# A change to a kernel

A Trainium2 kernel in raw Bass. Each change is traced through the code before it is run; then its result is given, and at the end why.

## The inputs

From the reference program:

~~~python
D_MODEL = 1024
BATCH = 1
SEQ = 256
DEPTH = 1
N_MEM = 256
EPS = 1e-6
FOX_HEADS = 8
FOX_HEAD_DIM = 64
FOX_WIDTH = FOX_HEADS * FOX_HEAD_DIM
Q_BLOCK = 128
GDN_HEADS = 4
GDN_HEAD_DIM = 128
GDN_WIDTH = GDN_HEADS * GDN_HEAD_DIM
CONV_WIDTH = 4
CHUNK = 64
MIX_WIDTH = FOX_WIDTH + GDN_WIDTH
IN_PROJ_SIZES = (FOX_WIDTH, FOX_WIDTH, FOX_WIDTH, FOX_HEADS,
                 GDN_WIDTH, GDN_WIDTH, GDN_WIDTH, GDN_WIDTH, GDN_HEADS, GDN_HEADS)
IN_PROJ_WIDTH = sum(IN_PROJ_SIZES)
SPLIT_POINTS = tuple(np.cumsum(IN_PROJ_SIZES)[:-1].tolist())
MEM_HEADS = 4
MEM_HEAD_DIM = D_MODEL // MEM_HEADS
D_FF = 2816
FFN_RESIDUAL_WEIGHT = 0.5
CONV_WIDTH_2 = D_MODEL
CONV_TAPS = 31
DIFF_HEADS = 8
DIFF_HEAD_DIM = 64
DIFF_V_DIM = 2 * DIFF_HEAD_DIM
QK_WIDTH = DIFF_HEADS * 2 * DIFF_HEAD_DIM
ATTN_WIDTH = DIFF_HEADS * DIFF_V_DIM
ROPE_THETA = 500000.0
ROPE_DIM = DIFF_HEAD_DIM // 4
IN_SIZES = (CONV_WIDTH_2, CONV_WIDTH_2, QK_WIDTH, QK_WIDTH, ATTN_WIDTH, D_MODEL, D_MODEL)
def setup_inputs(seed=0):
    out = dict(first_inputs(seed))
    for name, value in second_inputs(seed + 1).items():
        if name != "x":
            out[name + "_2"] = value
    return out
def setup_inputs(seed=0):
    import zlib
    import numpy as np
    out = dict(_drawn_inputs(seed))
    spreads = {}
    factors = {'ffn1_post_norm': 3.338,
     'gdn_out_norm': 3.304,
     'mix_post_norm': 2.901,
     'mem_pre_norm': 3.858,
     'mem_kv_norm': 2.733,
     'mem_post_norm': 3.343,
     'ffn2_pre_norm': 4.346,
     'ffn2_post_norm': 6.842,
     'norm1_g_2': 6.874,
     'conv_dw_b_2': 64.0,
     'conv_ln_g_2': 43.695,
     'conv_ln_b_2': 64.0,
     'b_pw2_2': 64.0,
     'q_norm_g_2': 8.0,
     'k_norm_g_2': 8.0,
     'lambda_q1_2': 64.0,
     'lambda_k1_2': 64.0,
     'lambda_q2_2': 8.0,
     'lambda_k2_2': 8.0,
     'subln_g_2': 39.775,
     'norm2_g_2': 6.784,
     'router_bias_2': 8.0}
    for name, (base, spread) in spreads.items():
        noise = np.random.default_rng([zlib.crc32(name.encode()), seed]).standard_normal(out[name].shape)
        drawn = base * np.exp(spread * noise) if base else spread * noise
        out[name] = __import__('jax').numpy.asarray(drawn.astype(out[name].dtype))
    for name, factor in factors.items():
        out[name] = (out[name] * factor).astype(out[name].dtype)
    return out
~~~

## The kernel

This version passes the check below. Parts that the changes do not touch are left out, as marked.

~~~python
from contextlib import ExitStack
import math
import numpy as np
import concourse.bass as bass
from concourse import mybir
F32 = mybir.dt.float32
F32R = mybir.dt.float32r
I32 = mybir.dt.int32
ALU = mybir.AluOpType
ACT = mybir.ActivationFunctionType
AX = mybir.AxisListType
P = 128
D = 1024
DC = D // P
S = 256
T = S // P
EPS = 1e-6
D_FF = 2816
FB = 256
NF = D_FF // FB
N_EXP = 64
NS = 4
SLOT = DC * 512 + 2 * D
# ... lines 24 to 28 left out
ARENA = 16448
class Steps:
    def __init__(self, eng, own):
        self.eng, self.own, self.count = eng, own, {}
    def __call__(self, ins, sem=None):
        sem = self.own if sem is None else sem
# ... lines 35 to 39 left out
        self.eng, self.full, self.free, self.n = eng, full, free, 0
# ... lines 41 to 52 left out
class Banks:
    def __init__(self, eng, full, free, banks):
        self.eng, self.full, self.free, self.banks, self.n = eng, full, free, banks, 0
    def fill(self):
        if self.n >= len(self.banks):
            self.eng.wait_ge(self.free, self.n - len(self.banks) + 1)
        self.n += 1
        return self.banks[(self.n - 1) % len(self.banks)]
    def take(self):
        self.n += 1
        self.eng.wait_ge(self.full, self.n)
        return self.banks[(self.n - 1) % len(self.banks)]
# ... lines 65 to 79 left out
def program(nc, A, out, ctx):
# ... lines 81 to 90 left out
    h = sb("h", [P, T, D])
    xn = sb("xn", [P, T, D])
# ... lines 93 to 101 left out
    earlier = sb("earlier", [P, 8, 8])
    eps = sb("eps", [P, 1])
    eps4 = sb("eps4", [P, 1])
    stat = sb("stat", [P, 32])
    sm = sb("sm", [P, 528])
    gainb = [sb(f"gainb{i}", [P, D]) for i in range(2)]
    preg = sb("preg", [P, 5, DC])
    arena = sb("arena", [P, ARENA])
    ps = [ctx.enter_context(nc.psum_tensor(f"bank{i}", [P, 512], F32)) for i in range(8)]
    hybrid_gates = nc.dram_tensor("hybrid_gates", [2, P, T, D], F32).ap()
    def view(t, start, shape):
        v = t[:, start:start + int(np.prod(shape))]
        names = "abcd"[:len(shape)]
        if len(shape) > 1:
            v = v.rearrange(f"p ({' '.join(names)}) -> p {' '.join(names)}",
                            **{k: s for k, s in zip(names, shape)})
        return v
    def carve(start, *shape):
        end = start + int(np.prod(shape))
        assert end <= ARENA, (start, shape)
        return view(arena, start, shape), end
    def every(ap, *shape):
        for _ in shape:
# ... lines 125 to 131 left out
    v_step, a_step, g_step = sem("vector_step"), sem("scalar_step"), sem("gpsimd_step")
# ... lines 133 to 139 left out
    mod_full, mod_free = sem("mod_parts_full"), sem("mod_parts_set")
    MOD_BANKS = (4, 5, 6, 7)
    release = []
    handed = []
    passed = []
    class Pe:
        def __init__(self, eng):
# ... lines 147 to 152 stand in the diff
            self.eng.wait_ge(loaded[b % NS], 16 * LOADS * (b // NS + 1))
            return b % NS
        def get(self):
            self.sets += 1
# ... lines 157 to 160 left out
        def released(self):
            release.append((psum_full, self.q.n))
    class Vec:
# ... lines 164 to 169 left out
        def ask(self):
            self.eng.sem_inc(scalar_in, 1)
        def answer(self):
            self.outs += 1
            self.eng.wait_ge(scalar_out, self.outs)
        def hand(self):
            b = self.q.take()
            handed.append((b, self.q.n))
            return b
        def pass_on(self, n):
            for _ in range(n):
                self.q.n += 1
                passed.append(((self.q.n - 1) % 8, self.q.n))
# ... lines 183 to 196 left out
    class Act:
        def __init__(self, eng):
            self.eng, self.do = eng, Steps(eng, a_step)
            self.mods = Banks(eng, mod_full, mod_free, MOD_BANKS)
# ... lines 201 to 205 left out
        def put(self):
            self.eng.sem_inc(scalar_out, 1)
# ... lines 208 to 214 left out
        def bank(self):
            self.hands += 1
            return ps[handed[self.hands - 1][0]]
        def hand(self):
            self.hands += 1
            return handed[self.hands - 1]
        def full(self, hand):
            self.eng.wait_ge(psum_full, hand[1])
            return ps[hand[0]]
        def root_table(self):
            self.do(self.eng.activation(stat[:, 30:31], eps[:], ACT.Sqrt))
    def act_norm(a, src):
        for t in range(T):
# ... lines 228 to 230 left out
            a.do(a.eng.activation(xn[:, t], src[:, t], ACT.Square, accum_out=stat[:, t:t + 1]))
            a.do(a.eng.activation(stat[:, 2 + t:3 + t], stat[:, t:t + 1], ACT.Sqrt, bias=eps[:],
                                  scale=1.0 / D))
            a.put()
        while a.between:
            a.between.pop(0)()
    def vec_norm_tile(v, src, t):
        v.answer()
        v.do(v.eng.reciprocal(stat[:, 4 + t:5 + t], stat[:, 2 + t:3 + t]))
        v.do(v.eng.tensor_scalar(xn[:, t], src[:, t], stat[:, 4 + t:5 + t], None, ALU.mult))
    def vec_norm(v, src):
        for t in range(T):
            vec_norm_tile(v, src, t)
            v.feed()
    BY_TILE = ((0, 0), (0, 1), (1, 0), (1, 1))
    BY_HALF = ((0, 0), (1, 0), (0, 1), (1, 1))
    def act_bank_norm(a, bank, weight, order):
        part = {1.0: eps, 0.5: eps4}[weight]
        scale = 1.0 / (D * weight * weight)
        for t, n in order:
            a.do(a.eng.activation(xn[:, t, n * 512:(n + 1) * 512], bank(t, n)[:], ACT.Square,
                                  accum_out=stat[:, 8 + 2 * t + n:9 + 2 * t + n]))
            if n == 0:
                a.do(a.eng.activation(stat[:, 12 + t:13 + t], stat[:, 8 + 2 * t:9 + 2 * t],
                                      ACT.Identity, bias=part[:], scale=scale))
            else:
# ... lines 257 to 275 stand in the diff
            b = v.q.take()
            if gain is None:
                v.do(v.eng.tensor_copy(dst[:, c:c + 2, :], view(ps[b], 0, (2, S))), psum_free)
            else:
                for k in range(2):
# ... lines 281 to 285 left out
    def vec_to_features_shared(v, dst, chunks, gain=None, shift=None):
        for c in range(0, chunks, 2):
# ... lines 288 to 291 left out
            if gain is None:
                ins = v.eng.tensor_copy(dst[:, c:c + 2, :], view(ps[b], 0, (2, S)))
            else:
                for k in range(2):
                    one = slice(c + k, c + k + 1)
                    more = (None, ALU.mult) if shift is None else \
# ... lines 298 to 303 left out
    def act_to_features(a, dst, chunks, gain=None, shift=None):
        for c in range(2, chunks, 4):
            b = a.take()
            if gain is None:
                a.eng.activation(dst[:, c:c + 2, :], view(ps[b], 0, (2, S)), ACT.Copy)\
                 .then_inc(psum_free, 1)
            else:
                for k in range(2):
                    one = slice(c + k, c + k + 1)
                    how, more = (ACT.Copy, {}) if shift is None else \
# ... lines 314 to 316 left out
                ins.then_inc(psum_free, 1)
    def pe_tiles_to_features(pe, src, chunks):
        banks = [pe.q.fill() for _ in range(0, chunks, 2)]
        full = pe.q.n
# ... lines 321 to 330 stand in the diff
            for k in range(2):
                for t in range(T):
                    ins = pe.eng.transpose(ps[b][:, k * S + t * P:k * S + (t + 1) * P],
                                           src(c + k, t), ident[:])
# ... lines 335 to 338 left out
    def pe_tokens(pe, lhs, n=512, bias=None):
        w = wide[pe.slot()]
        for t in range(T):
            b = pe.q.fill()
            for c in range(DC):
                ins = pe.eng.matmul(ps[b][:, 0:n], lhs[:, c, t * P:(t + 1) * P], w[:, c, 0:n],
                                    start=c == 0, stop=c == DC - 1 and bias is None)
            if bias is not None:
# ... lines 347 to 356 left out
                                        w[:, c, (f + k) * P:(f + k + 1) * P], rhs[:, c, :],
                                        start=c == 0, stop=c == DC - 1)
            ins.then_inc(psum_full, 1)
        pe.released()
# ... lines 361 to 373 stand in the diff
        a.root_table()
        act_bank_norm(a, lambda t, n: a.full(got[2 * n + t]), 1.0, BY_HALF)
    def weight(name):
        w = A[name]
# ... lines 378 to 381 left out
    class Sp:
        def __init__(self, eng):
            self.eng, self.block = eng, 0
        def load(self, parts):
# ... lines 386 to 390 left out
            assert len(pairs) == LOADS
# ... lines 392 to 397 left out
    ff_sg, ff_end = carve(0, 2, S)
    ff_tmp, ff_end = carve(ff_end, 2, S)
    addr = {t: nc.lookup_mloc(x).addr for t, x in (("arena", arena), ("xn", xn), ("xT", xT))}
    def parts_at(name, where, start, *shape):
        return nc.alloc_sbuf_tensor_at(name, [P, *shape], F32R, offset=addr[where] + 4 * start)
    ff_h = [parts_at(f"hidden_{x}", "arena", ff_end + i * 4 * S, 2, 2, S)
            for i, x in enumerate(("high", "low"))]
    ff_end += 8 * S
    PIECE = 8 * S
    ff_w = [[parts_at(f"w{p}_{x}", "arena", ff_end + (2 * p + i) * PIECE,
                      *((DC, 2, P) if p < 2 else (2, D)))
             for i, x in enumerate(("high", "low"))] for p in range(3)]
    assert ff_end + 6 * PIECE <= ARENA
    last_down = [parts_at(f"last_w2_{x}", "arena", ff_end + i * PIECE, 2, D)
                 for i, x in enumerate(("high", "low"))]
    x_high = parts_at("x_high", "xn", 0, DC, S)
    x_low = parts_at("x_low", "xT", 0, DC, S)
    PAIRS = ((0, 0), (0, 1), (1, 0))
    ff_bank = lambda t, n: ps[2 * t + n]
# ... lines 417 to 420 left out
    def ff_sems(tag):
        return [sem(f"{tag}_{x}") for x in ("gu_full", "silu_set", "hidden_set", "down_done")]
    def ff_weight_sems(tag):
        return [[sem(f"{tag}_{x}{p}") for p in range(3)] for x in ("high_set", "low_set")]
# ... lines 425 to 427 left out
    def act_cut_x(a, gain):
        got = [a.hand() for _ in range(DC // 2)]
        for k, hand in enumerate(got):
            bank = a.full(hand if k < 2 else got[-1] if k == 2 else hand)
            bank = ps[hand[0]]
            for m in range(2):
                c = 2 * k + m
                ins = a.eng.activation(x_high[:, c, :], bank[:, m * S:(m + 1) * S], ACT.Copy,
                                       scale=gain[:, c:c + 1])
            ins.then_inc(x_high_set, 1)
    def vec_cut_x(v, gain):
        for k in range(DC // 2):
            b = v.hand()
# ... lines 441 to 448 left out
    def pe_ff(pe, tag, n):
        gu_full, _, hidden_set, down_done = ff_sems(tag)
        _, low_set = ff_weight_sems(tag)
        assert pe.q.n % 8 == 4
        def second(a, j, first, last):
# ... lines 454 to 456 left out
            order = [(f, t) for f in range(2) for t in range(T)]
            for f, t in sorted(order, key=lambda x: x[1]) if last else order:
                for i, (w, x) in enumerate(PAIRS):
                    for m in range(2):
                        ins = pe.eng.matmul(
                            ff_bank(t, m)[:], ff_h[x][:, a % 2, f, t * P:(t + 1) * P],
# ... lines 463 to 465 left out
                if f == 1 and (last or t == T - 1):
                    ins.then_inc(down_done, 1)
        for a, j in rounds(pe.eng, n, PEEL):
# ... lines 469 to 471 left out
            for f in range(2):
                pe.eng.wait_ge(low_set[f], b + 1)
                bank = ps[4 + 2 * (a % 2) + f]
                for k in range(2):
                    for c in range(DC):
                        if a == f == k == c % 2 == 0:
                            pe.get()
                        for i, (w, x) in enumerate(PAIRS):
                            ins = pe.eng.matmul(bank[:, k * S:(k + 1) * S],
# ... lines 481 to 502 left out
    def act_ff(ac, tag, n, base):
        gu_full, silu_set, hidden_set, down_done = ff_sems(tag)
        high_set, _ = ff_weight_sems(tag)
# ... lines 506 to 511 left out
        for a, j in rounds(ac.eng, n, PEEL):
# ... lines 513 to 524 left out
            if 1 <= a < n - 1:
                ac.eng.wait_ge(down_done, b)
# ... lines 527 to 529 left out
    def vec_ff(v, tag, n, base):
        _, silu_set, hidden_set, down_done = ff_sems(tag)
# ... lines 532 to 538 left out
        for a, j in rounds(v.eng, n, PEEL):
            b = a + NS * j
            if a >= PEEL:
                v.eng.wait_ge(down_done, b - 1)
            for f in range(2):
# ... lines 544 to 548 left out
                v.eng.wait_ge(hidden_step, steps + 1)
                v.eng.tensor_copy(high, hid).then_inc(hidden_step, 1)
                v.eng.wait_ge(hidden_step, steps + 2)
                v.eng.tensor_tensor(low, hid, high.bitcast(F32), ALU.subtract)\
                 .then_inc(hidden_set, 1)
# ... lines 554 to 560 stand in the diff
        down_done = ff_sems(tag)[3]
        def pe_part(pe):
            base.append(pe.block)
            pe_tiles_to_features(pe, strided(xn), DC)
            pe_ff(pe, tag, NF)
            pe_mods(pe, (scale, shift))
        def vec_part(v):
            if first:
                v.ask()
                v.ask()
            vec_norm(v, h)
            if first:
                vec_cut_first(v, tag, base[0], 0)
                v.eng.wait_ge(gains_loaded, 16 * PRE_GAINS)
            vec_cut_x(v, preg[:, gain_at])
# ... lines 576 to 582 stand in the diff
            if first:
                act_cut_first(a, tag, base[0], 0)
                a.eng.wait_ge(gains_loaded, 16 * PRE_GAINS)
            act_cut_x(a, preg[:, gain_at])
            if first:
                act_cut_first(a, tag, base[0], 1)
            act_ff(a, tag, NF, base[0])
# ... lines 590 to 592 left out
            def bank(t, n):
                a.eng.wait_ge(down_done, NF + t)
                return ff_bank(t, n)
            act_bank_norm(a, bank, 0.5, BY_TILE)
# ... lines 597 to 600 left out
        def sp_part(sp):
# ... lines 602 to 604 left out
            for i in range(NF):
                at = slice(i * FB, (i + 1) * FB)
                if first and i == 0:
                    for k, w in enumerate((wg, wu)):
                        sp.eng.dma_start(wide[0][:, :, k * FB:(k + 1) * FB], w[:, :, at])\
                          .then_inc(first_gu_loaded, 16)
                    sp.load(lambda s: [(down[s][:, 0], wd[0, :, 0]),
                                       (down[s][:, 1, 0:512], wd[0, :, 1, 0:512]),
                                       (down[s][:, 1, 512:D], wd[0, :, 1, 512:D])])
                    continue
                sp.load(lambda s: [(wide[s][:, :, 0:FB], wg[:, :, at]),
                                   (wide[s][:, :, FB:2 * FB], wu[:, :, at]),
# ... lines 617 to 624 left out
    params.append((cT[:], A["c_2"][0].rearrange("(p c) -> p c", c=DC)))
# ... lines 626 to 633 left out
    params.append((ada_bias[:], A["b_ada_2"][0].rearrange("(j p c) -> p j c", j=6, c=DC)))
    params.extend((ada_gain[:, i], A[n][0].rearrange("(p c) -> p c", c=DC))
                  for i, n in enumerate(("norm1_g_2", "norm2_g_2")))
    mod_parts = view(arena, 13348, (2, D))
    mod_rows = nc.dram_tensor("modulation_rows", [2, GROUPS4, 2, D], F32).ap()
# ... lines 639 to 649 left out
            ins.then_inc(full, 1)
            yield
    def pe_mods(pe, which):
        pe.eng.wait_ge(c_set, 1)
# ... lines 654 to 660 stand in the diff
                b = a.mods.take()
                a.do(a.eng.activation(mod_parts[:, k // 2, k % 2 * 512:k % 2 * 512 + 512],
                                      ps[b][:], ACT.Copy), mod_free)
            return evict
        a.between = [one(k) for k in range(4)]
    def pool_mod_columns(eng, block):
        eng.wait_ge(mod_free, 4 * (block + 1))
# ... lines 668 to 677 left out
        both = modT[:, 2 * block:2 * block + 2]
# ... lines 679 to 685 left out
    def sp_mod(sp, which):
        for n in range(2):
            sp.project("w_ada_2", which * D + n * 512)
    gain_order = [n for s, n in zip("ABCD", (
        "ffn1_post_norm", "mix_post_norm", "mem_post_norm", "ffn2_post_norm")) if s in STAGES]
    STAGE_PARTS = {"A": dense("ffn1", 0, True, SCALE1, SHIFT1),
                   "D": dense("ffn2", 4, False, SCALE2, SHIFT2)}
    FH, FD = 8, 64
    GH, GD, CH = 4, 128, 64
# ... lines 695 to 702 left out
    def mixer():
# ... lines 704 to 722 left out
        tiles = [view(tail[3], D, (FH, P)), view(tail[1], 0, (FH, S))]
        softT = [view(tail[2], 0, (FH, P)), view(tail[0], 0, (2 * FH, P))]
        Mb = view(tail[2], D, (T, GH, P))
# ... lines 726 to 728 left out
        mix = xn
# ... lines 730 to 742 left out
        nF = xn[0:FH, 0, 512:512 + S]
# ... lines 744 to 792 left out
        def pe_part(pe):
            mm, tr, wait = pe.eng.matmul, pe.eng.transpose, pe.eng.wait_ge
            assert pe.q.n % 8 == 4
            pe_tiles_to_features(pe, strided(xn), DC)
# ... lines 797 to 800 left out
            def features(w, f):
# ... lines 802 to 807 left out
                if f:
                    release.append((act_full, to_act.n))
            def tokens(w, t):
# ... lines 811 to 815 left out
                if t:
                    release.append((act_full, to_act.n))
# ... lines 818 to 831 left out
            def key_products(rhs):
                for t in range(T):
                    b = to_vec.fill()
                    for hd in range(GH):
                        at = slice(t * P, (t + 1) * P)
                        ins = mm(ps[b][:, hd * P:(hd + 1) * P], kT[:, hd, at], rhs[:, hd, at],
                                 start=True, stop=True)
                    ins.then_inc(vec_full, 1)
            def scores(t):
                kw = (t + 1) * P
                for heads in bank_heads(t, FH):
                    b = to_vec.fill()
                    for k, hd in enumerate(heads):
                        r = slice(FD * (hd % 2), FD * (hd % 2 + 1))
# ... lines 846 to 851 left out
            def soft_to_keys(t, i):
                def go():
                    wait(exps_set, t + 1)
                    b = to_act.fill()
                    for n, (hd, k) in enumerate(soft_blocks[t][i:i + 4]):
                        ins = tr(ps[b][:, n * P:(n + 1) * P], tiles[t][:, hd, k * P:(k + 1) * P],
# ... lines 858 to 889 left out
            release.append((vec_full, to_vec.n))
# ... lines 891 to 992 left out
            for n in range(chunks):
                t, r0 = n // 2, CH * (n % 2)
                r = slice(r0, r0 + CH)
                at = slice(t * P + r0, t * P + r0 + CH)
# ... lines 997 to 1001 left out
                if n:
# ... lines 1003 to 1006 left out
                    for hd in range(GH):
                        mm(ps[read][r, hd * P:(hd + 1) * P], qdT[:, hd, at], state[:, hd, :],
# ... lines 1009 to 1012 left out
                if grown is not None:
# ... lines 1014 to 1023 left out
            w = [wide[pe.slot()] for _ in range(2)]
            banks = [pe.q.fill() for _ in range(4)]
            def product(half):
                for n in range(2):
                    for t in range(T):
                        for c in range(4 * half, 4 * half + 4):
                            ins = mm(ps[banks[2 * n + t]][:], xT[:, c, t * P:(t + 1) * P],
# ... lines 1031 to 1034 left out
                    if half:
                        release.append((psum_full, pe.q.n - 2 * (1 - n)))
            product(0)
            rows = [to_vec.fill() for _ in range(2)]
# ... lines 1039 to 1043 left out
                    if t and k % 2:
                        ins.then_inc(vec_full, 1)
            wait(gdn_features, 2)
            product(1)
            to_vec.emptied()
# ... lines 1049 to 1057 stand in the diff
            done = [0]
            def convolve(pair):
                wait(padded_set, pair + 1)
                for i in range(4):
                    for c in (2 * pair, 2 * pair + 1):
# ... lines 1063 to 1127 left out
            do(e.reciprocal(rr, ss))
# ... lines 1129 to 1159 left out
            for t in range(T):
                kw = (t + 1) * P
                for heads in bank_heads(t, FH):
                    b = mine.take()
                    of = slice(heads[0], heads[-1] + 1, 2)
                    do(tt(tiles[t][:, of, :], view(ps[b], 0, (len(heads), kw)),
                          along(Fq[:, t, of], kw), ALU.add), vec_free)
                diag = tiles[t][:, :, t * P:kw]
                do(tt(diag, diag, every(causal[:], FH), ALU.add))
                do(e.tensor_reduce(mx[:, t], tiles[t], AX.X, ALU.max))
# ... lines 1170 to 1173 left out
            def fox_values(t):
                if t == 0:
                    wait(exps_set, 2)
                    do(e.reciprocal(rden, den))
# ... lines 1178 to 1201 left out
            for n in range(chunks):
                t, r0 = n // 2, CH * (n % 2)
                r = slice(r0, r0 + CH)
# ... lines 1205 to 1223 left out
            do(e.reciprocal(orr, oss))
            for t in range(T):
                do(tt(o[:, t], o[:, t], along(orr[:, t], P), ALU.mult))
                do(tt(mix[:, t, 512:1024].rearrange("p (h d) -> p h d", h=GH), o[:, t],
                      gz[:, t].rearrange("p (h d) -> p h d", h=GH), ALU.mult))
                e.sem_inc(mixed, 1)
            for k in range(2):
# ... lines 1231 to 1237 stand in the diff
            act_to_features(a, xT, DC, preg[:, 1])
            mine = Banks(a.eng, act_full, act_free, ACT_BANKS)
            wait(gates_set, RAW)
            do(f(beta, raw[:, :, 8:12], ACT.Sigmoid))
# ... lines 1242 to 1251 left out
            def conv_part(part):
                wait(conv_set, part + 1)
                at = conv[:, 4 * part:4 * part + 4, :]
                do(f(at, at, ACT.Silu))
# ... lines 1256 to 1287 left out
            def fox_exps(t):
                wait(max_set, t + 1)
                for hd in range(FH):
                    do(f(tiles[t][:, hd, :], tiles[t][:, hd, :], ACT.Exp,
# ... lines 1292 to 1325 left out
    def memory():
        MH, HC = 4, 2
# ... lines 1328 to 1331 left out
        val, e = carve(e, T, D)
# ... lines 1333 to 1337 left out
        def mem_rows():
            flat = ring[mem_block[0] % NS][:]
            return view(flat, 0, (T, D)), view(flat, T * D, (T, D))
        mem_set, mem_ready = sem("mem_set"), sem("mem_scales_set")
        SQUARES, NORMED, FEATURES = 1, 2, 3
        def pe_transposes(pe, to):
            left = list(range(0, DC, 2))
            def bank():
                if not mem_block:
                    mem_block.append(pe.block)
                    pe.slot()
                    pe.eng.wait_ge(mem_set, NORMED)
                src = strided(mem_rows()[1])
                c = left.pop(0)
                b = to.fill()
                for k in range(2):
                    for t in range(T):
                        ins = pe.eng.transpose(ps[b][:, k * S + t * P:k * S + (t + 1) * P],
                                               src(c + k, t), ident[:])
                ins.then_inc(to.full, 1)
                if not left:
                    release.append((to.full, to.n))
            return bank
        def vec_scale(v):
            v.eng.wait_ge(mem_set, SQUARES)
            v.do(v.eng.reciprocal(stat[:, 24:26], stat[:, 22:24]))
            v.eng.sem_inc(mem_ready, 1)
        def act_squares(a):
            rows, normed = mem_rows()
            a.eng.wait_ge(loaded[mem_block[0] % NS], 16 * LOADS * (mem_block[0] // NS + 1))
            for t in range(T):
                a.do(a.eng.activation(normed[:, t], rows[:, t], ACT.Square,
                                      accum_out=stat[:, 20 + t:21 + t]))
            a.do(a.eng.activation(stat[:, 22:24], stat[:, 20:22], ACT.Sqrt, bias=eps[:],
                                  scale=1.0 / D))
            a.eng.sem_inc(mem_set, 1)
        def act_scale(a):
            rows, normed = mem_rows()
            a.eng.wait_ge(mem_ready, 1)
            for t in range(T):
                a.do(a.eng.activation(normed[:, t], rows[:, t], ACT.Copy,
                                      scale=stat[:, 24 + t:25 + t]))
# ... lines 1380 to 1388 left out
        def sp_rows(sp):
            src = A["mem"].rearrange("b (t p) d -> p (b t) d", p=P)
            sp.load(lambda s: [(view(ring[s][:], 0, (T, D))[:, t, a:b], src[:, t, a:b])
                               for t, a, b in ((0, 0, D), (1, 0, 512), (1, 512, D))])
        def pe_part(pe):
            mm, tr = pe.eng.matmul, pe.eng.transpose
            pe.eng.wait_ge(mem_set, FEATURES)
            for _ in range(2):
                pe_features(pe, memT)
            pe_tokens(pe, memT)
            pe_tiles_to_features(pe, strided(xn), DC)
            w = wide[pe.slot()]
            mine = len(release)
            release.append(None)
# ... lines 1403 to 1410 left out
            for _ in range(2):
                pe_features(pe, xT)
            pe.get()
            for t in range(T):
                for hd in range(0, MH, 2):
                    b = pe.q.fill()
                    for k in range(2):
                        for c in range(HC):
                            at = (hd + k) * HC + c
                            ins = mm(ps[b][:, k * S:(k + 1) * S], qT[:, at, t * P:(t + 1) * P],
                                     kT[:, at, :], start=c == 0, stop=c == HC - 1)
# ... lines 1422 to 1446 left out
        def vec_part(v):
            e, do = v.eng, v.do
            vec_norm(v, h)
# ... lines 1450 to 1463 left out
            scale = (MH / D) ** 0.5
# ... lines 1465 to 1471 left out
            v.ask()
            for t in range(T):
                v.answer()
                do(e.reciprocal(den[:, t], den[:, t]))
# ... lines 1476 to 1484 left out
                            "p h m q -> p (h m) q"), view(ps[b], 0, (4, P))), psum_free)
            v.feed()
            take(oT, 4)
            v.leave_out(LEFT_OUT)
# ... lines 1489 to 1495 stand in the diff
            for t in range(T):
                for hd in range(MH):
                    a.do(a.eng.activation(soft[:, t, hd, :], soft[:, t, hd, :], ACT.Exp,
                                          bias=mx[:, t, hd:hd + 1],
                                          accum_out=den[:, t, hd:hd + 1]))
                a.put()
# ... lines 1502 to 1517 left out
    BIAS0 = ARENA - D
    bias_rows, _ = carve(BIAS0, D)
# ... lines 1520 to 1522 left out
    def vec_gated_product(v, bank, gate, banks_done):
        def gated(t, n):
            at = slice(n * 512, (n + 1) * 512)
            v.do(v.eng.tensor_tensor(xn[:, t, at], bank(t, n)[:], gate[:, at], ALU.mult))
# ... lines 1527 to 1529 left out
        for t in range(T):
            v.eng.wait_ge(banks_done, 2 + t)
            gated(t, 1)
            v.do(v.eng.tensor_tensor(h[:, t], h[:, t], xn[:, t], ALU.add))
            v.ask()
    def hybrid():
        TAPS, MAPS, HD, HEADS = 31, 16, 64, 8
# ... lines 1537 to 1541 left out
        val, e = carve(e, T, D)
# ... lines 1543 to 1545 left out
        assert e <= BIAS0
        kT0 = qk_T0 + HEADS * S
        sq = view(arena, kT0, (T, MAPS, HD))
        rot_a, rot_b = (view(arena, kT0 + i * 512, (2 * T, MAPS, 8)) for i in range(2))
        tap_rows = arena[0:TAPS + 3, qk0 + 2048:qk0 + 2048 + D]
        tiles = [view(arena, 0, (MAPS, P)), view(arena, qk0, (MAPS, S))]
        softT = xT[:].rearrange("p c s -> p (c s)").rearrange("p (b q) -> p b q", q=P)
        y_attn = view(arena, qk_T0, (T, D))
        gate_attn = view(arena, kT0, (T, D))
        gate_conv = view(arena, 0, (T, D))
        gate1 = gainb[0][:]
        gate_parts = xn[:, 0].rearrange("p (n k) -> p n k", n=2)
        scratch = [xn[:, 1], view(arena, qk0, (D,))]
        gate_stored, gate_back = sem("hybrid_gate_stored"), sem("hybrid_gate_back")
        convT = xn
# ... lines 1561 to 1605 left out
        def pe_part(pe):
            mm, tr = pe.eng.matmul, pe.eng.transpose
            assert pe.q.n % 8 == 4, pe.q.n
            pe_tiles_to_features(pe, strided(xn), DC)
# ... lines 1610 to 1614 left out
            def features(to):
# ... lines 1616 to 1624 left out
                release.append((to.full, to.n))
            def tokens(to, w, lhs, t, bias=None):
                b = to.fill()
                for c in range(DC):
                    ins = mm(ps[b][:], lhs[:, c, t * P:(t + 1) * P], w[:, c, :], start=c == 0,
                             stop=c == DC - 1 and bias is None)
                if bias is not None:
                    ins = mm(ps[b][:], bias[0], bias[1], start=False, stop=True)
                ins.then_inc(to.full, 1)
            def projected(to):
# ... lines 1635 to 1637 left out
                release.append((to.full, to.n))
# ... lines 1639 to 1654 left out
            def scores(t):
                kw = (t + 1) * P
                for maps in bank_heads(t, MAPS):
                    b = to_vec.fill()
                    for k, m in enumerate(maps):
                        r = slice(HD * (m % 2), HD * (m % 2 + 1))
# ... lines 1661 to 1664 left out
            def soft_to_keys(t):
                wait(soft_set, t + 1)
                blocks = [(hd, k) for hd in range(HEADS) for k in range(t + 1)]
                for i in range(0, len(blocks), 4):
                    b = to_vec.fill()
                    for n, (hd, k) in enumerate(blocks[i:i + 4]):
                        ins = tr(ps[b][:, n * P:(n + 1) * P],
                                 tiles[t][:, 2 * hd, k * P:(k + 1) * P], ident[:])
# ... lines 1673 to 1701 left out
            for _ in range(4):
                projected(to_act)
            conv_to_tokens(0)
            for _ in range(2):
                projected(to_act)
            conv_to_tokens(1)
            for _ in range(2):
# ... lines 1709 to 1718 left out
            for _ in pe_mod_parts(pe, act_full, to_act.fill):
                release.append((act_full, to_act.n))
# ... lines 1721 to 1733 left out
            w = [wide[pe.slot()] for _ in range(2)]
# ... lines 1735 to 1741 left out
            release.append((vec_full, to_vec.n))
            y_features(0)
            tokens(to_vec, w[1], acc, 1, bias[1])
            release.append((vec_full, to_vec.n))
            w = [wide[pe.slot()] for _ in range(2)]
            for t in range(T):
# ... lines 1748 to 1751 left out
                for n in range(2):
                    tokens(to_vec, w[n], xT, t)
                    if t:
                        release.append((vec_full, to_vec.n))
            assert pe.q.n % 8 == 0, pe.q.n
            to_act.emptied()
            ring_left.append((vec_free, to_vec.n))
        def vec_part(v):
# ... lines 1760 to 1762 left out
            vec_norm(v, h)
# ... lines 1764 to 1777 left out
            for bits in (2.0 ** -5, 2.0 ** -15, None):
                part = float(np.float32(left)) if bits is None else round(left / bits) * bits
# ... lines 1780 to 1788 left out
            v.ask()
            do(e.memset(u[:, :, 0:TAPS - 1], 0.0))
            v.answer()
# ... lines 1792 to 1824 left out
            for i in range(2):
                at = slice(i * T, (i + 1) * T)
                do(tt(sq, qk[:, at], qk[:, at], ALU.mult))
                do(e.tensor_reduce(ss[:, at], sq, AX.X, ALU.add))
            v.ask()
            wait(convT_set, 4)
            do(tt(mean, sums[:, :, 0], sums[:, :, 1], ALU.add))
            do(ts(mean, mean, -1.0 / D, None, ALU.mult))
            v.ask()
            v.answer()
            do(e.reciprocal(ss, ss))
# ... lines 1836 to 1848 left out
            v.answer()
            do(e.reciprocal(var, var))
# ... lines 1851 to 1859 left out
            for t in range(T):
                for maps in bank_heads(t, MAPS):
                    b = mine.take()
                    dst = tiles[t][:, maps[0]:maps[-1] + 1:2, :]
                    got = view(ps[b], 0, (len(maps), (t + 1) * P))
                    if t:
                        do(cp(dst[:, :, 0:P], got[:, :, 0:P]))
                    do(tt(dst[:, :, t * P:], got[:, :, t * P:], every(causal[:], len(maps)),
                          ALU.add), vec_free)
                do(e.tensor_reduce(mx[:, t], tiles[t], AX.X, ALU.max))
                do(ts(mx[:, t], mx[:, t], -HD ** -0.5, None, ALU.mult))
                v.ask()
            def weigh(t):
                kw = (t + 1) * P
                do(e.reciprocal(den[:, t], den[:, t]))
                do(ts(den[:, t, 1::2], den[:, t, 1::2], lam[:, 2:3], None, ALU.mult))
                do(tt(tiles[t], tiles[t], along(den[:, t], kw), ALU.mult))
                do(tt(tiles[t][:, 0::2, :], tiles[t][:, 0::2, :], tiles[t][:, 1::2, :], ALU.add))
# ... lines 1878 to 1884 left out
            def attended(t):
                for c in range(0, D, 512):
# ... lines 1887 to 1891 left out
                v.ask()
            def sub_norm(t):
                v.answer()
                do(e.reciprocal(oss[:, t], oss[:, t]))
# ... lines 1896 to 1900 left out
            def conv_part(t, n):
                at = slice(n * 512, (n + 1) * 512)
                b = mine.take()
                do(tt(xn[:, t, at], ps[b][:], gate_conv[:, t, at], ALU.mult), vec_free)
            def merged(t):
                do(tt(y_attn[:, t], y_attn[:, t], xn[:, t], ALU.add))
# ... lines 1907 to 1911 left out
            v.answer()
            weigh(0)
            keys(0)
            v.ask()
            attended(0)
            v.answer()
# ... lines 1918 to 1931 left out
            def product(t):
                for n in range(2):
                    at = slice(n * 512, (n + 1) * 512)
                    b = mine.take()
                    do(tt(xn[:, t, at], ps[b][:], gate1[:, at], ALU.mult), vec_free)
                do(tt(h[:, t], h[:, t], xn[:, t], ALU.add))
                v.ask()
# ... lines 1939 to 1944 left out
        def act_part(a):
# ... lines 1946 to 1951 left out
            a.put()
# ... lines 1953 to 1985 left out
            a.put()
# ... lines 1987 to 1992 left out
            do(f(var, var, ACT.Sqrt, bias=eps[:], scale=1.0 / D))
            a.put()
# ... lines 1995 to 2012 left out
            def exps(t):
                a.get()
                for m in range(MAPS):
                    do(f(tiles[t][:, m, :], tiles[t][:, m, :], ACT.Exp, scale=HD ** -0.5,
                         bias=mx[:, t, m:m + 1], accum_out=den[:, t, m:m + 1]))
                a.put()
# ... lines 2019 to 2032 left out
            a.put()
            a.get()
            do(f(oss[:, 1], oss[:, 1], ACT.Sqrt, bias=eps[:], scale=1.0 / P))
            a.put()
# ... lines 2037 to 2040 left out
        gate_scratch = view(arena, kT0 + 1024, (D,))
        def sp_part(sp):
            for lo in (0, D, 512, D + 512, *range(2 * D, 6 * D, 512)):
                sp.project("w_in_2", lo)
            sp_mod(sp, GATE1)
            for lo in range(6 * D, 7 * D, 512):
# ... lines 2047 to 2054 left out
    def experts():
        GROUPS, PER, TOP_GROUPS, SCALE = 8, 8, 4, 2.5
        SEATS, LANES, STEPS = 32, 4, 32
# ... lines 2058 to 2060 left out
        def rounded(name, start, *shape):
            n = int(np.prod(shape))
            assert start + n <= ARENA
            return parts_at(name, "arena", start, *shape), start + n
# ... lines 2065 to 2096 left out
        assert e <= BIAS0
        ties, x = carve(tables0, N_EXP)
        order, x = carve(x, N_EXP)
# ... lines 2100 to 2107 left out
        assert x <= tables0 + 2 * D
# ... lines 2109 to 2117 left out
        packed = [x[:].rearrange("p a b -> p (a b)").rearrange("p (c n) -> p c n", c=DC)
                  for x in (xn, xT)]
# ... lines 2120 to 2138 left out
        PIECE_C = DC // 4
# ... lines 2140 to 2157 left out
        def pe_part(pe):
            mm, tr, wait = pe.eng.matmul, pe.eng.transpose, pe.eng.wait_ge
            for _ in pe_mod_parts(pe, psum_full, pe.q.fill):
# ... lines 2161 to 2163 left out
            pe_tiles_to_features(pe, strided(xn), DC)
# ... lines 2165 to 2182 left out
            base.append(pe.block)
            s = pe.slot()
            def shared_gu(f, k):
                for c in range(DC):
                    at = slice((2 * k + f) * P, (2 * k + f + 1) * P)
                    ins = mm(ps[4 + f][:, k * S:(k + 1) * S], wide[s][:, c, at], xT[:, c, :],
# ... lines 2189 to 2198 left out
            def pick(q, k):
                bank = ps[6 + k % 2]
                for n in range(2):
                    c = 2 * k + n
                    for t in range(T):
                        for x, part in enumerate((tok_high, tok_low)):
                            ins = mm(bank[:, n * 256:(n + 1) * 256], part[:, t, c, :],
# ... lines 2206 to 2224 left out
            few = slice(0, N_EXP)
# ... lines 2226 to 2237 left out
            mm(ps[7][few, 200:202], order[few], number[few, N_EXP:N_EXP + 2], start=True, stop=True)
# ... lines 2239 to 2255 left out
            for t in range(T):
                at = slice(t * P, (t + 1) * P)
                mm(ps[6][:, at], turnT[few, at], now, start=True, stop=False)
                mm(ps[6][:, at], ones[few], shift, start=False, stop=True)
                ins = mm(ps[6][:, S + t * P:S + (t + 1) * P], gatesT[few, at], now, start=True,
# ... lines 2261 to 2266 left out
            release.append((shared_done, 1))
# ... lines 2268 to 2276 left out
            for i in range(STEPS):
# ... lines 2278 to 2281 left out
                for part in range(4):
                    wait(gu_in[part], 16 * LANES * (i + 1))
                    for c in range(PIECE_C * part, PIECE_C * (part + 1)):
                        for g, s in enumerate(lanes):
                            at = half * P + g * SEATS
                            ins = mm(ps[4 + half][SEATS * g:SEATS * (g + 1), :],
                                     packed[q % 2][:, c, at:at + SEATS], wide[s][:, c, :],
# ... lines 2289 to 2306 left out
                for n in range(2):
                    if more:
                        wait(packed_set, 4 * (q + 1) + 2 * half + n + 1)
                    for j in range(2):
                        for g, s in enumerate(lanes):
                            r = slice(SEATS * g, SEATS * (g + 1))
# ... lines 2313 to 2326 left out
        def vec_part(v):
# ... lines 2328 to 2429 left out
            def choose(q):
                at = slice(2 * LANES * q, 2 * LANES * (q + 1))
# ... lines 2432 to 2503 left out
        def sp_part(sp):
# ... lines 2505 to 2514 left out
            def piece(g, x, k, **how):
                at = slice(PIECE_C * k, PIECE_C * (k + 1))
# ... lines 2517 to 2553 left out
    def _(eng):
        pe = Pe(eng)
        eng.wait_ge(consts, 1)
        for i, (pe_part, _, _, _) in enumerate(stages):
# ... lines 2558 to 2562 left out
    def _(eng):
# ... lines 2564 to 2566 left out
        for i, (_, vec_part, _, _) in enumerate(stages):
# ... lines 2568 to 2572 left out
    def _(eng):
# ... lines 2574 to 2577 left out
        for i, (_, _, act_part, _) in enumerate(stages):
# ... lines 2579 to 2588 left out
    def _(eng):
# ... lines 2590 to 2643 left out
    def _(eng):
        sp = Sp(eng)
        eng.dma_start(h[:], A["x"].rearrange("b (t p) d -> p (b t) d", p=P)).then_inc(x_loaded, 16)
        for _, _, _, sp_part in stages:
# ... lines 2648 to 2661 left out
~~~

## The check

Each version is built for the chip and then run in the instruction-level simulator with its race detector on. The run must end, and the outputs must be finite and agree with the reference within bounds. A version can fail by a data race, a semaphore race, a deadlock, NaN or inf, wrong values, a read of memory that it has not written, or a refusal by the build. The simulator fills memory that was never written with NaN and refuses most reads of bytes that still belong to an earlier tile.

## Change 1, to the kernel above

~~~diff
--- before.py
+++ after.py
@@ -147,6 +147,7 @@
             self.eng, self.q = eng, Queue(eng, psum_full, psum_free)
             self.mods = Banks(eng, mod_full, mod_free, MOD_BANKS)
             self.block = self.sets = 0
+            self.mods_before = None
         def slot(self):
             b = self.block
             self.block += 1
@@ -257,19 +258,18 @@
                 a.do(a.eng.activation(stat[:, 14 + t:15 + t], stat[:, 9 + 2 * t:10 + 2 * t],
                                       ACT.Sqrt, bias=stat[:, 12 + t:13 + t], scale=scale))
                 a.put()
-    def vec_residual(v, bank):
+    def vec_residual(v, bank, start, order):
         g = v.gain()
-        for t in range(T):
-            tiles = [bank(t, n) for n in range(2)]
-            v.answer()
-            v.do(v.eng.reciprocal(stat[:, 16 + t:17 + t], stat[:, 14 + t:15 + t]))
-            for n in range(2):
-                at = slice(n * 512, (n + 1) * 512)
-                v.do(v.eng.scalar_tensor_tensor(xn[:, t, at], tiles[n][:],
-                                                stat[:, 16 + t:17 + t], g[:, at],
-                                                ALU.mult, ALU.mult))
-            v.do(v.eng.tensor_tensor(h[:, t], h[:, t], xn[:, t], ALU.add))
-            v.ask()
+        scaled = view(arena, start, (T, D))
+        for t, n in order:
+            at = slice(n * 512, (n + 1) * 512)
+            v.do(v.eng.tensor_tensor(scaled[:, t, at], bank(t, n)[:], g[:, at], ALU.mult))
+            if n:
+                v.answer()
+                v.do(v.eng.reciprocal(stat[:, 16 + t:17 + t], stat[:, 14 + t:15 + t]))
+                v.do(v.eng.scalar_tensor_tensor(h[:, t], scaled[:, t], stat[:, 16 + t:17 + t],
+                                                h[:, t], ALU.mult, ALU.add))
+                v.ask()
         v.eng.sem_inc(gain_used, 1)
     def vec_to_features(v, dst, chunks, gain=None, tell=True):
         for c in range(0, chunks, 2):
@@ -321,10 +321,14 @@
         for t in range(T):
             pe.get()
             for c in range(chunks):
+                if pe.mods_before is not None and t == c % 2 == 0:
+                    assert banks[c // 2] == MOD_BANKS[c // 2]
+                    pe.eng.wait_ge(mod_free, pe.mods_before + c // 2 + 1)
                 ins = pe.eng.transpose(ps[banks[c // 2]][:, c % 2 * S + t * P:c % 2 * S + (t + 1) * P],
                                        src(c, t), ident[:])
                 if t == T - 1 and c % 2:
                     ins.then_inc(psum_full, 1)
+        pe.mods_before = None
     def pe_to_features(pe, src, chunks):
         for c in range(0, chunks, 2):
             b = pe.q.fill()
@@ -361,13 +365,8 @@
     def pe_product(pe, lhs):
         for _ in range(2):
             pe_tokens(pe, lhs)
-    def vec_product_residual(v):
-        got = [v.hand() for _ in range(3)]
-        def bank(t, n):
-            if t and n:
-                got.append(v.hand())
-            return ps[got[2 * n + t]]
-        vec_residual(v, bank)
+    def vec_product_residual(v, start):
+        vec_residual(v, lambda t, n: ps[v.hand()], start, BY_HALF)
         v.give_back(4)
     def act_product_norm(a):
         got = [a.hand() for _ in range(4)]
@@ -554,7 +553,6 @@
                 if a + 1 < n:
                     cut(a + 1, j, f)
             cut(a, j, 2)
-        v.eng.wait_ge(down_done, n)
     cut_ahead = {}
     def dense(tag, gain_at, first, scale, shift):
         base = []
@@ -576,7 +574,10 @@
             if first:
                 vec_cut_first(v, tag, base[0], 1)
             vec_ff(v, tag, NF, base[0])
-            vec_residual(v, ff_bank)
+            def bank(t, n):
+                v.eng.wait_ge(down_done, NF + t)
+                return ff_bank(t, n)
+            vec_residual(v, bank, ff_end + 2 * PIECE, BY_TILE)
         def act_part(a):
             a.root_table()
             act_norm(a, h)
@@ -654,7 +655,7 @@
         for _ in which:
             for _ in pe_mod_parts(pe, mod_full, pe.mods.fill):
                 release.append((mod_full, pe.mods.n))
-        pe.eng.wait_ge(mod_free, pe.mods.n)
+        pe.mods_before = pe.mods.n - len(MOD_BANKS)
     def act_mods(a):
         def one(k):
             def evict():
@@ -1049,9 +1050,9 @@
         def vec_part(v):
             e, do, wait = v.eng, v.do, v.eng.wait_ge
             tt, ts, cp = e.tensor_tensor, e.tensor_scalar, e.tensor_copy
+            vec_norm(v, h)
             do(e.memset(qkvP[:, :, 0:PAD], 0.0))
             do(e.memset(bias16[:, 8:12], 0.0))
-            vec_norm(v, h)
             vec_to_features_shared(v, xT, DC, preg[:, 1])
             v.feed()
             mine = Banks(e, vec_full, vec_free, VEC_BANKS)
@@ -1231,7 +1232,7 @@
                 b = mine.take()
                 do(cp(xT[:, 4 + 2 * k:6 + 2 * k, :], view(ps[b], 0, (2, S))), vec_free)
                 e.sem_inc(gdn_features, 1)
-            vec_product_residual(v)
+            vec_product_residual(v, 0)
         def act_part(a):
             f, do, wait = a.eng.activation, a.do, a.eng.wait_ge
             act_norm(a, h)
@@ -1489,7 +1490,7 @@
             v.feed()
             v.ask()
             cut_ahead["vec"](v)
-            vec_product_residual(v)
+            vec_product_residual(v, 12288)
         def act_part(a):
             act_norm(a, h)
             a.get()
~~~

### Trace

1. Hunks in order.
- `Pe` gains `mods_before`, a build-time field.
- `vec_residual` multiplies PSUM by the gain into `scaled` (arena), then after `answer` applies the reciprocal and adds into `h`. It no longer writes `xn`.
- `pe_tiles_to_features` gains `mod_free` waits before banks 4 to 7.
- `vec_product_residual` takes hands one at a time in `BY_HALF`.
- `vec_ff` loses `wait_ge(down_done, n)`; `dense` gets a `bank` that waits for NF + t, with start `ff_end + 2 * PIECE`.
- `pe_mods` replaces its closing wait with `mods_before`.
- The mixer's two memsets move after `vec_norm`.
- The mixer and memory pass starts 0 and 12288.

2. Do the deferred modulation waits guard the right banks? The two entries of `which` together make four fills, and `a.between` has four evictions of one bank each. After stage A `pe.mods.n` is 4 and `mods_before` is 0. Fills 1, 2, 3, 4 use banks 4, 5, 6, 7. The mixer asserts `pe.q.n % 8 == 4`, so its four `fill` calls return 4, 5, 6, 7, and the new assertion holds. At t = 0, c = 0, 2, 4, 6 wait for `mod_free` 1, 2, 3, 4. The chained `t == c % 2 == 0` selects just these. Odd c uses the same bank after its even c, and t = 1 follows in PE order. After stage D n is 8 and the waits are 5 to 8; hybrid carries the same assertion. Every overwritten bank is covered.

3. Can the deferral deadlock? The old wait was for the same total and came before `fill` and `pe.get()`. Now PE passes these first and then waits. ACT puts its norm statistics and runs evictions from `a.between`, whose products PE has already issued. Nothing in the printed eviction needs a new transpose. Stage D's fills were already throttled by `mods.fill`. The new wait is no earlier than the old one, so it adds no cycle.

4. Is `down_done` right after the removed wait? PE increments once per round for a < NF - 1, and for the last round once after each t, sorted by t. With NF = 11 that is 10, then 11 and 12. `bank(0, n)` waits for 11 and `bank(1, n)` for 12. The trailing wait in `vec_ff` was for 11, so the new ones are at least as strong, and t = 1 no longer leans on ACT. Banks 0, 1 are complete at 11 and banks 2, 3 at 12.

5. What does `scaled` overwrite in `dense`? `ff_end` is 512 + 512 + 2048 = 3072 and PIECE is 2048, so `scaled` occupies [7168, 9216). That is exactly `ff_w[1][0]`, a high weight piece. `last_down` is [3072, 7168), which the last down products still read while t = 1 runs; it does not meet `scaled`. `mod_parts` is [13348, 15396), also clear. PE's last reads of `ff_w[1][0]` precede the final `second` products in PE order, and MATMULs complete in program order, so `down_done` 11 covers them. VectorE's `low` cut from that piece preceded the low weight PE waited for. This reuse closes.

6. Product residual: `pe_product` calls `pe_tokens` for n = 0 and n = 1, each filling t = 0, 1. Arrival is (0,0), (1,0), (0,1), (1,1). `BY_HALF` is the same, and each lambda call takes one hand. `handed` thus keeps four entries in the old order for `act_product_norm`. `answer` occurs at (0,1) and (1,1), matching ACT's two puts after n = 1. There are still two `ask` calls, and `give_back(4)` follows both answers, so ACT has finished with the banks.

7. Mixer start 0: `scaled` is [0, 2048). Product operands are `xT` and ring weights. PE's second half follows `wait(gdn_features, 2)`, and the first hand follows the first bank of product(1), behind earlier PE work. The stage's full arena map and ACT's last uses are left out, so no overlap can be asserted.

8. Memory start 12288: `scaled` is [12288, 14336), inside `ff_w[2]`, [11264, 15360). `cut_ahead["vec"](v)` runs just before. The first cuts shown are indices 0 and 1, which fill [3072, 11264); the down piece is `cut(a, j, 2)` inside `vec_ff`. ACT reaches `act_ff` only after stage D's norm of `h`. Could `scaled` cover `oT`, which the product may still be reading when bank (0,0) is handed? The carve lines for `oT` are left out, so this stays a risk rather than a finding. The first cuts, indices 0 and 1, do not touch the region.

9. Operands: `tensor_tensor` has one PSUM input and one SBUF input, which respects the single-PSUM-input limit. `scalar_tensor_tensor` reads two SBUF tensors and a [P, 1] scalar, all starting at partition 0. Shapes are [128, 512] and [128, 1024] in fp32. `v.do` is used throughout for the chained reads. Algebra: (bank · gain) · r + h equals the old value apart from rounding.

10. Does reading before `answer` overlap ACT? Yes. At `down_done` 11 ACT squares bank (0,0) while VectorE multiplies out of the same bank; the product path does the same on `psum_full`. Formerly `answer` placed VectorE after ACT for that t. Both accesses are reads: ACT writes `xn` and `stat`, VectorE writes `scaled`, so no value can change. The Trainium skill's PSUM page nevertheless says simultaneous ScalarE and VectorE reads of one bank and quadrant collide on silicon. The check is the simulator's race detector; whether it counts two reads as a conflict is not shown by the code. This is the riskiest access.

11. The moved memsets: they now follow `vec_norm` and still precede VectorE's later mixer work. `qkvP` padding is used under `wait(padded_set, pair + 1)`. The other reader of `bias16` is left out. `xn`, no longer written by the residual, gets its next contents from `act_norm` and `vec_norm`.

12. Weighing: counts, bank order, operands and the printed arena ranges agree. The riskiest access is VectorE's early read beside ACT's square; both only read, and `down_done` or `psum_full` orders each after PE's writes. The second is `scaled` against unseen carves. A bank-conflict report is the likeliest failure, but no printed conflicting write establishes one, so the version is expected to pass.

Verdict before the run: it passes the check (chance of passing: 66 in 100).

### Result

The version failed with a data race.

~~~text
PsumBankConflict: PSUM bank conflict (core 0): Activation READ(bank0) and the earlier DVE READ(bank0) both use PSUM bank 0, partitions 0-31, and nothing orders them: the earlier instruction is DVE instruction #112 and engine Activation is only synchronized with DVE instructions through #111.
Prior Instruction I-7351 : DVE TensorTensor wait:S[ffn1_down_done]>=11 out=[dt.float32@arena_set+7168:[[16448, 128], [1, 512]]] in=[dt.float32@bank0_set:[[512, 128], [1, 512]], dt.float32@gainb0_set:[[1024, 128], [1, 512]]] op=AluOpType.mult  update:S[vector_step]++1
Current Instruction I-10294 : ACT Activation wait:S[ffn1_down_done]>=11 out=[dt.float32@xn_set:[[2048, 128], [1, 512]], dt.float32@stat_set+8:[[32, 128], [1, 1]]] in=[dt.float32@bank0_set:[[512, 128], [1, 512]], 0, 1, 0] func=ActivationFunctionType.Square  update:S[scalar_step]++1
~~~

## Trying a fix

Step 10 found it: after `ffn1_down_done` 11, DVE #112 (I-7351, TensorTensor) and Activation's Square (I-10294) both read bank 0, and ACT is synchronized only through #111. A repair must order each bank's two reads; one `put`/`answer` per bank also covers the product path.

~~~diff
--- before.py
+++ after.py
@@ -258,5 +258,5 @@
                 a.do(a.eng.activation(stat[:, 14 + t:15 + t], stat[:, 9 + 2 * t:10 + 2 * t],
                                       ACT.Sqrt, bias=stat[:, 12 + t:13 + t], scale=scale))
-                a.put()
+            a.put()
     def vec_residual(v, bank, start, order):
         g = v.gain()
@@ -264,7 +264,7 @@
         for t, n in order:
             at = slice(n * 512, (n + 1) * 512)
+            v.answer()
             v.do(v.eng.tensor_tensor(scaled[:, t, at], bank(t, n)[:], g[:, at], ALU.mult))
             if n:
-                v.answer()
                 v.do(v.eng.reciprocal(stat[:, 16 + t:17 + t], stat[:, 14 + t:15 + t]))
                 v.do(v.eng.scalar_tensor_tensor(h[:, t], scaled[:, t], stat[:, 16 + t:17 + t],
~~~

ACT now gives four puts and VectorE takes four answers, in the same `BY_TILE` or `BY_HALF` order, so every multiply follows the Square of its bank; the last answer of a tile also covers its Sqrt. ACT waits for nothing new, and the multiplies that VectorE's answers now hold back signal no other engine, so no cycle arises. The risk is a left-out caller of `act_bank_norm` that would unbalance the count, or a hidden arena race of `scaled` in the mixer or memory stage. Passing is more likely than not. Chance of passing: 77 in 100.

The patched version passed the check.

The run confirms that one `put` and one `answer` per bank clear the reported conflict and that the counts pair; it was not run on a chip. The patch cures the fault. It gives up the overlap of a bank's multiply with its own `Square`, and holds each n = 0 multiply behind the `Identity` and each n = 1 multiply behind the `Sqrt` too, slightly more order than needed. The forecast's extra `act_bank_norm` caller was a guess at left-out lines. No run tested the other hunks alone.

## Why change 1 failed

The Trainium skill's PSUM page decides the case: two engines may not access one bank and quadrant at the same time, reads against reads included. It measured such reads colliding on trn2, with an error status and mostly wrong data, so a chip run whose reads overlap would be harmed. Before the change, `v.answer()` stood ahead of VectorE's first read of a tile, and ScalarE's `put()` followed both of its squares.

The trace in hindsight. Step 10 found the exact pair, including "at `down_done` 11 ACT squares bank (0,0) while VectorE multiplies out of the same bank", then discounted it with "Both accesses are reads" and "no value can change". The first is true; the second assumed that one read cannot harm another. The PSUM page it cited says colliding readers mostly get wrong data, and the check counts a PSUM bank conflict as a data race.

Step 12 repeated the error with "no printed conflicting write establishes one". The printed `act_bank_norm`, with its `put()` only under the n = 1 branch, beside a multiply placed before `v.answer()`, showed the missing order.

Step 6 matched the answers to the puts but did not ask whether the reads preceding them were ordered. Step 4's count of 11 and step 5's offset 7168 agree with the message. The risk over `oT` in step 8 was not named as a fault; the patched version leaves start 12288 as it was and passes.

To carry over. When a change moves a PSUM read ahead of the wait that placed it after another engine's read of that bank and quadrant, treat the two reads as a conflict unless something else orders them. A shared wait on the producer orders neither reader against the other.
